# A change to a kernel

A Trainium2 kernel in raw Bass. Each change is traced through the code before it is run; then its result is given, and at the end why.

## The inputs

From the reference program:

~~~python
D_MODEL = 1024
BATCH = 1
SEQ = 512
DEPTH = 2
HEAD_DIM = 64
ROPE_THETA = 10000.0
Q_BLOCK = 128
A_HEADS = 8
A_KV_HEADS = 2
A_WINDOW = 128
B_HEADS = 4
IDX_HEADS = 4
IDX_DIM = 64
IDX_TOPK_MAX = 256
IDX_W_SCALE = (IDX_HEADS * IDX_DIM) ** -0.5
C_HEADS = 4
C_NOPE = 64
C_ROPE = 32
C_V = 64
C_Q_RANK = 256
C_KV_RANK = 128
A_Q = A_HEADS * HEAD_DIM
A_KV = A_KV_HEADS * HEAD_DIM
B_Q = B_HEADS * HEAD_DIM
B_KV = HEAD_DIM
IDX_Q = IDX_HEADS * IDX_DIM
IN_SPLITS = (A_Q, A_KV, A_KV, B_Q, B_KV, B_KV, IDX_Q, IDX_DIM, IDX_HEADS, C_Q_RANK, C_KV_RANK, C_ROPE)
IN_COLS = A_Q + 2 * A_KV + B_Q + 2 * B_KV + IDX_Q + IDX_DIM + IDX_HEADS + C_Q_RANK + C_KV_RANK + C_ROPE
MIX_WIDTH = A_HEADS * HEAD_DIM + B_HEADS * HEAD_DIM + C_HEADS * C_V
N_EXPERTS = 16
N_GROUPS = 4
EXPERTS_PER_GROUP = N_EXPERTS // N_GROUPS
TOP_K = 2
D_EXPERT = 256
DEEPNORM_ALPHA = (2 * DEPTH) ** 0.25
DEEPNORM_BETA = (8 * DEPTH) ** -0.25
LN_EPS = 1e-5
RMS_EPS = 1e-6
N_A_LAYERS = DEPTH // 2
def setup_inputs(seed=0):
    out = dict(first_inputs(seed))
    for name, value in second_inputs(seed + 1).items():
        if name != "x":
            out[name + "_2"] = value
    return out
def setup_inputs(seed=0):
    import zlib
    import numpy as np
    out = dict(_drawn_inputs(seed))
    spreads = {}
    factors = {'attn_sinks': 6.903, 'c_q_norm_g': 8.0, 'c_kv_norm_g': 8.0}
    for name, (base, spread) in spreads.items():
        noise = np.random.default_rng([zlib.crc32(name.encode()), seed]).standard_normal(out[name].shape)
        drawn = base * np.exp(spread * noise) if base else spread * noise
        out[name] = __import__('jax').numpy.asarray(drawn.astype(out[name].dtype))
    for name, factor in factors.items():
        out[name] = (out[name] * factor).astype(out[name].dtype)
    return out
~~~

## The kernel

This version passes the check below. Parts that the changes do not touch are left out, as marked.

~~~python
from contextlib import ExitStack
import numpy as np
import concourse.bass as bass
from concourse import mybir
F32, F32R, I32 = mybir.dt.float32, mybir.dt.float32r, mybir.dt.int32
ALU = mybir.AluOpType
ACT = mybir.ActivationFunctionType
AX = mybir.AxisListType
P, T, D, L = 128, 512, 1024, 2
KD = D // P
NT = T // P
HD = 64
# ... lines 13 to 18 left out
GK = 11
# ... lines 20 to 33 left out
W_FULL, W_KR, W_VA, W_VB, W_UP, W_DOWN = KD * P, KD * 64, KD * P, KD * 68, 12 * P, GK * P
FIRST = [("head", 8), ("head", 9), ("head", 10), ("vb", 0), ("c", 0), ("c", 1), ("c", 2), ("kr", 0), ("va", 0), ("head", 4),
         ("head", 0), ("head", 1), ("head", 2), ("head", 3), ("head", 5), ("head", 6), ("head", 7), ("up", 0)]
F_SIZE = {"head": W_FULL, "c": W_FULL, "va": W_FULL, "vb": W_VB, "kr": W_KR, "up": W_UP}
# ... lines 38 to 41 left out
def build_program(nc, a, out):
    keys_dram = [nc.dram_tensor(f"keys_scratch_{n}", (P, KD * T), F32R, kind="Internal").ap() for n in ("hi", "lo")]
    with ExitStack() as ctx:
# ... lines 45 to 51 left out
        def flat(t):
            return t[:, :, :].rearrange("p k t -> p (k t)")
# ... lines 54 to 57 left out
        xs_hi = sb("xs_hi", [P, KD, T], F32R)
        at_xs_lo = cursor[0]
        xs_lo = sb("xs_lo", [P, KD, T], F32R)
# ... lines 61 to 67 left out
        sum1, sum2, sq = sb("sum1", [P, T]), sb("sum2", [P, T]), sb("squares", [P, 2, T])
        at_rstd = cursor[0]
        rstd = sb("rstd", [P, T])
        at_tmp = cursor[0]
        tmp = sb("tmp", [P, 2, T])
# ... lines 73 to 77 left out
        ngain = sb("ngain", [P, 13, KD])
# ... lines 79 to 86 left out
        nsink, cg, lng = sb("neg_sinks", [P, 8]), sb("c_gain", [P, 3]), sb("ln_gain", [P, 4, KD])
# ... lines 88 to 110 left out
        hs_hi, hs_lo = sb("h_hi", [P, GK, T], F32R), sb("h_lo", [P, GK, T], F32R)
# ... lines 112 to 147 left out
        u0, uw = sb("pool_u", [P, 16 + T]), sb("pool_sum", [P, 2, 16 + T])
# ... lines 149 to 161 left out
        w2_hi, w2_lo = sb("w_ahead_hi", [P, 2, W_FULL], F32R), sb("w_ahead_lo", [P, 2, W_FULL], F32R)
        FOUR_HI = [w2_hi[:, 0, :], w2_hi[:, 1, :], w_hi[:, 0, 0:W_FULL], w_hi[:, 1, 0:W_FULL]]
        FOUR_LO = [w2_lo[:, 0, :], w2_lo[:, 1, :], w_lo[:, 0, 0:W_FULL], w_lo[:, 1, 0:W_FULL]]
        FOUR_BANKS = (0, 1, 5, 6, 7, 4)
        AHEAD = [[F_SIZE[FIRST[q][0]] for q in range(4)], [W_FULL] * 4]
        ps = ctx.enter_context(nc.psum_tensor("ps", [P, 8, T], F32))
        STAT, RB, MB = 2, 3, 4
# ... lines 169 to 175 left out
        acc_free = [sem(f"acc_free{b}") for b in range(RING)]
        consts_made = sem("consts_made")
        tile_ready, xs_hi_done, xs_ready = sem("tile_ready"), sem("xs_hi_done"), sem("xs_ready")
        sq_ready, sq_used = sem("squares_ready"), sem("squares_used")
        x_new, x_landed = sem("x_new"), [sem(f"x_landed{s}") for s in range(2)]
# ... lines 181 to 212 left out
        hk_ready, hk_hi_done, hk_split = sem("hk_ready"), sem("hk_hi_done"), sem("hk_split")
        hk_stored, hk_landed, pos_landed = [sem(f"hk_stored{i}") for i in range(3)], sem("hk_landed"), sem("pos_landed")
        k_hi_done, k_ready = sem("k_hi_done"), sem("k_ready")
        tab_in, tab_done = sem("tab_in"), sem("tab_done")
        y_final, out_stored = sem("y_final"), sem("out_stored")
        JL, AL = N_JOBS // 2, N_ACC // 2
        SECOND = ["ffn0", "pool", "ffn1", "ffn2", "dilated", "ffn3"]
        PAIRS = {"f": 30, "p": 12, "d": 22}
        JS = {n: L * JL + sum(PAIRS[m[0]] for m in SECOND[:i]) for i, n in enumerate(SECOND)}
        AS = {n: L * AL + JS[n] - L * JL for n in SECOND}
        FILL = {"ffn0": 2 * L, "pool": 5, "pool_out": 6, "ffn1": 7, "ffn2": 8, "dilated": 9, "ffn3": 10}
        NORM = {n: 6 + i for i, n in enumerate(
# ... lines 225 to 231 stand in the diff
        COPIES = 12
        def batches():
            for qt in range(NT):
                k0 = max(qt - 1, 0)
                yield dict(sinks=True, tiles=slice(0, 4), at=qt * P, units=[
                    dict(q=heads[64 * h:64 * h + 64, t, qt * P:qt * P + P],
                         keys=[(heads[64 * h:64 * h + 64, 4, k0 * P:qt * P + P], 0)],
                         W=(qt - k0 + 1) * P, mask=mask_a[:, (0 if qt else P):2 * P], scale=0.125,
                         sink=4 * h + t, col=4 * h + t, o=P * t + 64 * h,
                         v=[va[:, b, 64 * h:64 * h + 64] for b in range(k0, qt + 1)]) for t in range(4) for h in range(2)])
            for qt in range(NT):
                yield dict(sinks=False, tiles=slice(6, 8), at=qt * P, units=[
                    dict(q=qc[0:96, h, qt * P:qt * P + P], keys=[(kc[0:96, h, 0:qt * P + P], 0)],
                         W=(qt + 1) * P, mask=mask_c[:, (3 - qt) * P:T], scale=96 ** -0.5, sink=None, col=h, o=64 * h,
                         v=[vc[:, b, 64 * h:64 * h + 64] for b in range(qt + 1)]) for h in range(4)])
            for qt in range(NT):
                yield dict(sinks=False, tiles=slice(4, 6), at=qt * P, units=[
                    dict(q=heads[64 * (h % 2):64 * (h % 2) + 64, 5 + h // 2, qt * P:qt * P + P],
                         keys=[(heads[64 * (h % 2):64 * (h % 2) + 64, 7, 0:qt * P + P], 0)],
                         W=(qt + 1) * P, mask=maskb[:, qt, 0:(qt + 1) * P], scale=0.125, sink=None, col=h, o=64 * h,
                         v=[vb[:, b, 0:64] for b in range(qt + 1)]) for h in range(4)])
        def units_d(e):
            for h in range(2):
                r = slice(64 * h, 64 * h + 64)
                for c in range(4):
                    cols = slice(c * P, c * P + P)
                    yield dict(q=[dq[r, g, cols] for g in range(3)],
                               keys=[(dq[r, 3, :], 0), (dq[r, 4, cols], T), (dq[r, 5, cols], T + P)],
                               W=T + 2 * P, mask=c, scale=0.125, sink=None,
                               v=[dv[:, b, 3 * P * e + g * P + 64 * h:3 * P * e + g * P + 64 * h + 64]
                                  for b, g in ((0, 0), (1, 0), (2, 0), (3, 0), (c, 1), (c, 2))],
# ... lines 263 to 268 stand in the diff
        UN = [dict(un, B=B, last=i == len(ba["units"]) - 1) for B, ba in enumerate(BA) for i, un in enumerate(ba["units"])]
        LAST = [n for n, un in enumerate(UN) if un["last"]]
# ... lines 271 to 273 left out
        KEY_TILES = [(0, 1, 2), (3, 4, 5), (6, 7)]
# ... lines 275 to 280 left out
        def _(sp):
            def load(jp, s, n, src):
                sp.wait_ge(w_split, 2 * jp + s + 1)
                sp.dma_start(stage[:, s, 0:n], src).then_inc(w_landed[s], 16)
            for s in range(2):
                half = slice(s * KD // 2, (s + 1) * KD // 2)
# ... lines 287 to 350 left out
            for name in SECOND:
                j = JS[name]
                if name[0] == "f":
                    n = int(name[3])
                    for g in range(2):
                        first = 1 if n + g == 0 else 0
                        with sp.Fori(first, GK) as i:
                            for s in range(2):
                                load(j + 15 * g + i, s, W_FULL, one(a["f_gu"], n * 44 + g * 22 + s + 2 * i))
                        with sp.Fori(0, 4) as i:
# ... lines 361 to 372 stand in the diff
                else:
                    def qk(p2, e):
                        with sp.Fori(0, 3) as i:
                            for s in range(2):
                                load(j + p2 * 9 + 6 * e + i, s, W_FULL, one(a["d_qk"], p2 * 12 + 6 * e + 2 * i + s))
# ... lines 378 to 391 left out
        def _(pool):
# ... lines 393 to 404 left out
            for l in range(L):
                ahead = 4 if l > 0 else 2
                pool.wait_ge(w_split, RING + 2 * l * JL + ahead)
                for i in range(ahead, 18):
                    jp, s_, n = l * JL + i // 2, i % 2, F_SIZE[FIRST[i][0]]
# ... lines 410 to 426 left out
                for st in range(STEPS):
                    pool.wait_ge(dn_hi, 2 * (l * STEPS + st) + 2)
                    nc.gpsimd.tensor_tensor(m_lo[5][:, :], dn_stage[1][:, :], m_hi[5][:, :].bitcast(F32), ALU.subtract).then_inc(dn_lo_pool, 1)
                add_up(l * 16 + 8, x)
            add_up(SQ["ffn0"])
# ... lines 432 to 434 left out
            for name in ("ffn0_out", "pool", "pool_out", "ffn1", "ffn1_out", "ffn2"):
# ... lines 436 to 444 stand in the diff
            hold(pool, acc_full, 2 * (AS["ffn2"] + 30))
            for t, d in ((ks_hi, keys_dram[0]), (ks_lo, keys_dram[1])):
                pool.dma_start(flat(t), d).then_inc(hk_landed, 16)
            add_up(SQ["dilated"])
            hold(pool, place_free, L + 3)
            pool.dma_start(flat(mask_d), a["mask_d"]).then_inc(mask_landed, 16)
# ... lines 451 to 453 left out
        def _(pe):
# ... lines 455 to 457 left out
                return pe.matmul(o, ll, rh, start=False, stop=stop)
# ... lines 459 to 468 stand in the diff
                                     xs_hi[:, k, :], xs_lo[:, k, :], k == 0, k == KD - 1)
                        if k == KD - 1:
                            last.then_inc(acc_full, 1)
            def first_four(jp, ap, fill, M3=P, meanwhile=None):
                pe.wait_ge(w_split, 2 * (jp + 1) + 2 + RING)
                for b in range(2):
                    pe.wait_ge(acc_free[b], ap + 1)
                for k in range(KD):
                    if k == KD - 1 and meanwhile is not None:
                        meanwhile()
                    pe.wait_ge(xs_ready, 8 * fill + k + 1)
# ... lines 480 to 485 left out
            def job(jp, s, ap, b, hi, lo, K=KD, M=P, waits=None, before=None, order=None, bank=None):
                begin(jp, s, ap, b)
                b = b if bank is None else bank
                for i, k in enumerate(order or range(K)):
                    if before is not None:
                        before(k)
                    if waits is not None:
                        pe.wait_ge(waits[0], waits[1] + k + 1)
                    last = three(ps[0:M, b, :], w_hi[:, s, k * M:k * M + M], w_lo[:, s, k * M:k * M + M],
                                 hi[:, k, :], lo[:, k, :], i == 0, i == K - 1)
                last.then_inc(acc_full, 1)
# ... lines 497 to 508 left out
            def norm_sums(n0, values=None):
                for m in (None, KD - 2, KD - 1):
                    if m is None:
                        pe.wait_ge(sq_used, n0 + KD)
                    else:
                        pe.wait_ge(sq_ready, n0 + m + 1)
                    for q in range(NT):
                        at = slice(q * P, q * P + P)
                        if values is not None:
                            pe.matmul(ps[:, STAT, 0:8], sum1[:, at] if m is None else values[:, m, at],
                                      pick[:, 8 * q + 32:8 * q + 40], start=m is None and q == 0, stop=False)
                        last = pe.matmul(ps[:, STAT, 0:8], sum2[:, at] if m is None else sq[:, m % 2, at],
                                         pick[:, 8 * q:8 * q + 8], start=m is None and q == 0 and values is None,
                                         stop=m == KD - 1 and q == NT - 1)
                    if m is not None:
                        last.then_inc(sq_used, 1)
# ... lines 525 to 531 left out
            def spread(n, banks):
                pe.wait_ge(rstd_ready, n + 1)
                for i, b in enumerate(banks):
                    for q in range(NT):
                        last = pe.matmul(ps[:, b, q * P:q * P + P],
                                         small[:, 4 * i + q:4 * i + q + 1].to_broadcast([P, P]), ident[:, :],
                                         start=True, stop=True)
                last.then_inc(rb_full, 1)
# ... lines 540 to 712 left out
            for l in range(L):
# ... lines 714 to 780 left out
                with_stats(l * 16, lambda m: job(j + 9 + m // 2, m % 2, c + 12 + (m + 1) // 2, 1 - m % 2, xs_hi, xs_lo,
                                                 before=mixed if m == 0 else None,
# ... lines 783 to 799 left out
                moe(l, c)
                keep_clock(4)
# ... lines 802 to 807 stand in the diff
                    job(j + 2, s, c, s, hi, lo, bank=FOUR_BANKS[4 + s])
                for s in range(2):
                    job(j + 3, s, c + 1, s, hi, lo)
            def dense(name):
                j, c, n = JS[name], AS[name], int(name[3])
                first_jobs(name, j, c)
                for g in range(2):
# ... lines 815 to 818 left out
                    if g == 0:
                        with pe.Fori(0, 4) as i:
                            for s in range(2):
                                job(j + 11 + i, s, c + 11 + i, s, hs_hi, hs_lo, K=GK, waits=h_tiles if s == 0 else None)
                with_stats(SQ[name + "_out"],
                           lambda m: job(j + 26 + m // 2, m % 2, c + 26 + m // 2, m % 2, hs_hi, hs_lo, K=GK,
                                         waits=h_tiles if m == 0 else None))
                keep_clock(3)
                spread(NORM[name + "_out"], [RB])
                keep_clock(5 if n < 3 else 0)
# ... lines 829 to 834 stand in the diff
                        job(j + 4 + g, s, c + 4 + g, s, po_hi[:, 2 * g:2 * g + 2, :], po_lo[:, 2 * g:2 * g + 2, :], K=2)
                with_stats(SQ["pool_out"], lambda m: job(j + 8 + m // 2, m % 2, c + 8 + m // 2, m % 2, xs_hi, xs_lo,
                                                         waits=(xs_ready, FILL["pool_out"] * 8) if m == 0 else None))
                keep_clock(3)
                spread(NORM["pool_out"], [RB])
                keep_clock(5)
            def dilated():
                j, c = JS["dilated"], AS["dilated"]
                def two_pairs(p2):
                    n_rope, n_unit, n_v = L * N_ROPE + p2 * 12, L * UNITS + p2 * 16, p2 * 6
                    for e in range(2):
                        jp, cp = j + p2 * 9 + 6 * e, c + p2 * 9 + 6 * e
                        if p2 + e > 0:
                            pe.wait_ge(o_split, p2 * 16 + 8 * e)
                        for i in range(6):
                            hi, lo = (xs_hi, xs_lo) if i < 3 else (ks_hi, ks_lo)
                            late = 1 if p2 + e == 0 and i in (2, 3) else 0
# ... lines 852 to 862 stand in the diff
                            if i >= 3:
                                pe.wait_ge(act_copied, L * COPIES + n_v + i - 2)
# ... lines 865 to 884 left out
        def _(act):
            copy = lambda o, i: nc.scalar.activation(o, i, ACT.Copy)
            def split(jp, s, n, free_at=None):
                act.wait_ge(w_landed[s], 16 * jp + 16)
                if free_at is not None:
                    act.wait_ge(acc_full, free_at)
                copy(w_hi[:, s, 0:n], stage[:, s, 0:n]).then_inc(w_hi_done, 1)
            def split_first(jp, q, n=W_FULL, free_at=None):
                act.wait_ge(w_landed[q % 2], 16 * (jp + q // 2) + 16)
                if free_at is not None:
                    act.wait_ge(acc_full, free_at)
                copy(FOUR_HI[q][:, 0:n], stage[:, q % 2, 0:n]).then_inc(w_hi_done, 1)
            def square(n, s, t):
                act.wait_ge(sq_used, n + 1)
                nc.scalar.activation(sq[:, s:s + 1, :], t, ACT.Square).then_inc(sq_ready, 1)
            def take_x(name):
                for m in range(KD):
                    act.wait_ge(x_new, X_NEW[name] + m + 1)
                    t, hi = x[:, m, :], xs_hi[:, m, :]
# ... lines 904 to 909 stand in the diff
                    act.wait_ge(tile_ready, 8 * f + m + 1)
                    for o in (x[:, m, :], xs_hi[:, m, :]):
                        last = nc.scalar.activation(o, norm_tile(m), ACT.Identity, bias=lng[:, g + 1, m:m + 1],
                                                    scale=lng[:, g, m:m + 1])
                    last.then_inc(xs_hi_done, 1)
            def last_layer_norm():
                f = 2 * L
# ... lines 917 to 927 stand in the diff
                    last = copy(rot[32 * h:32 * h + 32, b, :], ps[32 * (h ^ 1):32 * (h ^ 1) + 32, bank, :])
                last.then_inc(rot_ready, 1)
            def attend(l):
                c0, N = l * UNITS, len(UN)
                def exps(n):
# ... lines 933 to 938 left out
                    nc.scalar.activation(prob[:, b, 0:un["W"]], prob[:, b, 0:un["W"]], ACT.Exp, bias=nmax[:, B % 2, i:i + 1],
                                         scale=-1.0, accum_out=sums_a[:, B % 2, i:i + 1]).then_inc(p_exp, 1)
# ... lines 941 to 945 left out
                for n in range(N + 6):
                    if n + 2 < N:
                        exps(n + 2)
                    if n < N:
                        W = UN[n]["W"]
# ... lines 951 to 961 left out
            def attend_wide(U, c0, hi_of):
# ... lines 963 to 969 left out
                for n in range(N + 1):
# ... lines 971 to 976 left out
                    if n < N:
                        W = U[n]["W"]
# ... lines 979 to 990 left out
            def down_squares(n0, j1, c1, n_w, after, Y=y):
                with act.Fori(0, 3) as i:
                    for s in range(2):
                        split(j1 + i, s, n_w, 2 * (c1 + i) + s + 1)
                        act.wait_ge(acc_free[s], c1 + 2 + i)
                        square(n0 + 2 * i + s, s, Y[:, bass.ds(2 * i + s, 1), :])
                def last_square(i):
                    act.wait_ge(acc_free[i], c1 + 5)
                    square(n0 + 6 + i, i, Y[:, 6 + i:7 + i, :])
                m6, m7 = 2 * (c1 + 3) + 1, 2 * (c1 + 3) + 2
# ... lines 1001 to 1007 stand in the diff
                    split(j1 + 3, 1, W_FULL, m7)
                elif after == "ffn3":
                    last_square(0)
                    split_first(j1 + 3, 0)
# ... lines 1012 to 1023 stand in the diff
                gu0, st0 = l * 4 * STEPS, l * STEPS
                def hi(st, u):
# ... lines 1026 to 1030 left out
                    copy(parts(m_hi[u]), staged(u)).then_inc(gu_hi if u < 4 else dn_hi, 1)
# ... lines 1032 to 1087 left out
            for l in range(L):
                j, c = l * JL, l * AL
                act.preload_act_table(ACT.Exp)
                def index_relu(n):
# ... lines 1092 to 1095 left out
                    nc.scalar.activation(rl[:, n % 2, 0:(qt + 1) * P], ps[:, 6 + n % 2, 0:(qt + 1) * P], ACT.Relu,
                                         scale=1.0 / 16).then_inc(ix_relu, 1)
# ... lines 1098 to 1104 stand in the diff
                    else:
                        split(j + 9, 0, W_FULL, 2 * c + 17)
                    if l > 0 and i in (2, 3):
                        act.wait_ge(acc_free[i % 2], c + 2)
                    if kind == "head":
                        rotate(2 * c + i, i % 2, bank)
                    elif kind == "c":
                        act.wait_ge(acc_full, 2 * c + i + 1)
                        copy(cfeat[:, n, :], ps[:, bank, :]).then_inc(c_copied, 1)
                        act.drain().then_inc(acc_free[i % 2], 1)
# ... lines 1115 to 1144 left out
                for m in range(KD):
                    if m < 6:
                        split(j + 10 + m // 2, m % 2, W_FULL, 2 * (c + 12) + m + 2)
                    act.wait_ge(acc_free[1 - m % 2], c + 14 + (m + 1) // 2)
# ... lines 1149 to 1151 left out
                copy(gates_t[:, :], ps[0:E, 1, :]).then_inc(logits_copied, 1)
                act.drain().then_inc(acc_free[1], 1)
                act.wait_ge(logits_full, l + 1)
# ... lines 1155 to 1163 stand in the diff
                    layer_norm(2 * l + 2, 2)
                else:
                    last_layer_norm()
            def dense(name, after):
                j, c, n = JS[name], AS[name], int(name[3])
# ... lines 1169 to 1175 left out
                for g in range(2):
                    jg, c_g, n_g = j + 15 * g, c + 15 * g, 22 * n + GK * g
                    i0 = 2 - 2 * g
                    if name == "ffn2" and g == 0:
                        for ms in KEY_TILES:
# ... lines 1181 to 1187 stand in the diff
                    silu_pair(jg + 10, c_g + 10, n_g + 10, W_DOWN, W_DOWN)
                    if g == 0:
                        with act.Fori(0, 3) as i:
# ... lines 1191 to 1199 left out
                down_squares(SQ[name + "_out"], j + 27, c + 26, W_DOWN, after)
            dense("ffn0", "pool")
# ... lines 1202 to 1211 stand in the diff
            for m in range(8):
                n_w = 2 * P if m < 6 else W_FULL
                split(j + 5 + m // 2, m % 2, n_w, 2 * c + 8 + m + 1)
                act.wait_ge(tile_ready, 8 * (1 + 2 * L) + m + 1)
                copy(xs_hi[:, m, :], tmp[:, m % 2, :]).then_inc(xs_hi_done, 1)
# ... lines 1217 to 1224 left out
            for p2 in range(2):
                for e in range(2):
                    jp, cp = j + p2 * 9 + 6 * e, c + p2 * 9 + 6 * e
                    for i in range(6):
                        first = p2 + e == 0 and i < 2
                        if not first:
# ... lines 1231 to 1237 stand in the diff
                            copy(rot[:, i % 2, :], ps[:, i % 2, :]).then_inc(v_evacuated, 1)
                            act.drain().then_inc(acc_free[i % 2], 1)
                            split(jp + 4 + i // 2, i % 2, W_FULL, 2 * cp + 7 + i)
# ... lines 1241 to 1249 left out
        def _(v):
            V = nc.vector
            tt, ts, stt = V.tensor_tensor, V.tensor_scalar, V.scalar_tensor_tensor
            def split(jp, s, n):
                v.wait_ge(w_hi_done, 2 * jp + s + 1)
                tt(w_lo[:, s, 0:n], stage[:, s, 0:n], w_hi[:, s, 0:n].bitcast(F32), ALU.subtract).then_inc(w_split, 1)
            def split_first(jp, q, n=W_FULL):
                v.wait_ge(w_hi_done, 2 * jp + q + 1)
                tt(FOUR_LO[q][:, 0:n], stage[:, q % 2, 0:n], FOUR_HI[q][:, 0:n].bitcast(F32), ALU.subtract).then_inc(w_split, 1)
# ... lines 1259 to 1296 left out
            def norm(n, kind, n0, half=False, meanwhile=None):
                norm_columns(n, kind, n0, half)
                if meanwhile is not None:
                    meanwhile()
                hold(v, rb_full, n + 1)
            def low_part(name, m):
                v.wait_ge(xs_hi_done, 8 * FILL[name] + m + 1)
                t, hi, lo = x[:, m, :], xs_hi[:, m, :].bitcast(F32), xs_lo[:, m, :]
                if name == "dilated":
                    t, hi, lo = by_class(t), by_class(hi, True), by_class(lo, True)
# ... lines 1307 to 1319 stand in the diff
                            v.wait_ge(xs_hi_done, 8 * f + m + 1)
                            tt(xs_lo[:, m, :], x[:, m, :], xs_hi[:, m, :].bitcast(F32), ALU.subtract).then_inc(xs_ready, 1)
                    v.drain()
            def rope(a2, r, b, dst, cos, sin, bank=None):
# ... lines 1324 to 1327 left out
                tt(tmp[:, b:b + 1, :], rot[:, b:b + 1, :], sin, ALU.mult).then_inc(acc_free[b], 1)
# ... lines 1329 to 1396 left out
            def attend_wide(U, c0, hi_of, lo_of):
                N, d0 = len(U), c0 - L * UNITS
                def mask_scores(n):
# ... lines 1400 to 1403 left out
                    src = ps[:, bank:bank + 2, :].rearrange("p b t -> p (b t)")[:, 0:W]
# ... lines 1405 to 1421 left out
            def out_tile(ap, s, m, Y, add):
                v.wait_ge(acc_full, 2 * ap + s + 1)
                ym = Y[:, bass.ds(m, 1), :]
                if add:
                    tt(ym, ym, ps[:, s:s + 1, :], ALU.add).then_inc(acc_free[s], 1)
                else:
                    ts(ym, ps[:, s:s + 1, :], 1.0, None, ALU.mult).then_inc(acc_free[s], 1)
            def out_tiles(j1, c1, n_w, after, Y, add, tile=None):
                tile = tile or out_tile
                with v.Fori(0, 3) as i:
# ... lines 1432 to 1451 stand in the diff
                scores, biased, rank, chosen = rt[:, 2, :], rt[:, 3, :], rt[:, 4, :], rt[:, 5, :]
# ... lines 1453 to 1630 left out
            for l in range(L):
# ... lines 1632 to 1705 left out
                for m in range(KD):
# ... lines 1707 to 1710 left out
                    stt(x[:, m, :], x[:, m, :], ALPHA, ps[:, b, :], ALU.mult, ALU.add).then_inc(acc_free[b], 1)
                layer_norm(3 * l + 1, 2 * l + 1, x, l * 16)
                v.wait_ge(r_tanh, l + 1)
                v.wait_ge(dc_made, l + 1)
                ts(dc[:, C_UPPER:C_UPPER + P], mask_a[:, 0:P], 0.0, None, ALU.is_equal)
# ... lines 1716 to 1724 stand in the diff
                v.drain().then_inc(place_free, 1)
# ... lines 1726 to 1746 stand in the diff
            def dense(name, after):
                j, c, n = JS[name], AS[name], int(name[3])
                for i in range(2):
                    scale_gate(c + i, FOUR_BANKS[2 * i])
                    hidden(c + i, 22 * n + i, i, FOUR_BANKS[2 * i + 1])
                for g in range(2):
# ... lines 1753 to 1759 left out
                    def gate_up(i0, i1):
                        with v.Fori(i0, i1) as i:
                            hidden_tile(i)
                    if g == 0:
# ... lines 1764 to 1770 stand in the diff
                        gate_up(5, 6)
                        v.wait_ge(hk_stored[1], 32)
# ... lines 1773 to 1778 stand in the diff
                        angles()
                    split(jg + GK, 0, W_DOWN)
                    scale_gate(c_g + GK - 1)
                    split(jg + GK, 1, W_DOWN)
# ... lines 1783 to 1788 left out
                    out_tiles(jg + 12, c_g + GK, W_DOWN, after if g == 1 else "same", y, g == 1)
# ... lines 1790 to 1820 left out
            def keys_input(ms):
                for m in ms:
# ... lines 1823 to 1831 stand in the diff
            V.memset(u0[:, 0:16], 0.0)
            V.memset(uw[:, 0, 0:16], 0.0)
            V.memset(uw[:, 1, 0:16], 0.0)
# ... lines 1835 to 1845 stand in the diff
                for i in range(g + 1):
                    dst = uw[:, i % 2, :]
                    v.drain()
                    tt(dst[:, 16:16 + T], src[:, 16:16 + T], src[:, 16 - (1 << i):16 + T - (1 << i)], ALU.add)
                    src = dst
# ... lines 1851 to 1868 left out
            out_tiles(j + 9, c + 8, W_FULL, "ffn1", y, False)
# ... lines 1870 to 1874 left out
            cos, sin = dtab[:, 0:1, :], dtab[:, 1:2, :]
            q_tab = [t[:, :].rearrange("p (a t) -> p a t", a=1) for t in (sum1, sum2)]
# ... lines 1877 to 1879 left out
            for p2 in range(2):
                for e in range(2):
                    jp, cp = j + p2 * 9 + 6 * e, c + p2 * 9 + 6 * e
                    for i in range(6):
                        first = p2 + e == 0 and i < 2
# ... lines 1885 to 1891 stand in the diff
                    attend_wide(UD[e], L * UNITS + p2 * 16 + 8 * e,
                                lambda un: dm_hi[un["row"]:un["row"] + 64, bass.ds(2 * p2 + e, 1), un["at"]:un["at"] + P],
                                lambda un: dm_lo[un["row"]:un["row"] + 64, bass.ds(2 * p2 + e, 1), un["at"]:un["at"] + P])
            def back_in_order(ap, s, m, Y, add):
                v.wait_ge(acc_full, 2 * ap + s + 1)
                ts(Y[:, bass.ds(m, 1), :].rearrange("p a (i c) -> p a c i", c=4),
                   ps[:, s:s + 1, :].rearrange("p a (c i) -> p a c i", c=4), 1.0, None, ALU.mult).then_inc(acc_free[s], 1)
            out_tiles(j + 19, c + 18, 4 * P, "ffn3", yd, False, back_in_order)
# ... lines 1900 to 2003 left out
~~~

## The check

Each version is built for the chip and then run in the instruction-level simulator with its race detector on. The run must end, and the outputs must be finite and agree with the reference within bounds. A version can fail by a data race, a semaphore race, a deadlock, NaN or inf, wrong values, a read of memory that it has not written, or a refusal by the build. The simulator fills memory that was never written with NaN and refuses most reads of bytes that still belong to an earlier tile.

## Change 1, to the kernel above

~~~diff
--- before.py
+++ after.py
@@ -225,7 +225,7 @@
             ["ffn0", "ffn0_out", "pool", "pool_out", "ffn1", "ffn1_out", "ffn2", "ffn2_out",
              "dilated", "dilated_out", "ffn3", "ffn3_out"])}
         SQ = {n: 8 * (i - 6) + 32 for n, i in NORM.items()}
-        DILATED_BANKS = (4, 5)
+        PAIRED = {"pool": (5, 6), "dilated": (4, 5)}
         X_NEW = {"pool": 0, "ffn1": 8, "ffn2": 16, "dilated": 24, "ffn3": 32}
         GAIN = {"ffn0": 0, "ffn0_out": 1, "pool": 2, "pool_out": 3, "ffn1": 4, "ffn1_out": 5, "ffn2": 6,
                 "ffn2_out": 7, "dilated": 8, "dilated_out": 9, "ffn3": 10, "ffn3_out": 11, "keys": 12}
@@ -263,6 +263,10 @@
                                row=64 * h, at=c * P)
         def by_class(t, ordered=False):
             return t.rearrange("p (c i) -> p c i", c=4) if ordered else t.rearrange("p (i c) -> p c i", c=4)
+        def key_place(m):
+            if m in KEY_TILES[0]:
+                return tuple(t[:, :, :].rearrange("p a (k t) -> p (a k) t", t=T)[:, m, :] for t in (w2_hi, w2_lo))
+            return hs_hi[:, GK - KD + m, :], hs_lo[:, GK - KD + m, :]
         def norm_tile(m):
             return (tmp, rot)[m // 2 % 2][:, m % 2, :]
         BA, UD = list(batches()), [list(units_d(e)) for e in range(2)]
@@ -361,12 +365,12 @@
                             for s in range(2):
                                 load(j + 15 * g + 11 + i, s, W_DOWN, one(a["f_dn"], n * 16 + g * 8 + s + 2 * i))
                 elif name == "pool":
-                    for q in range(4):
-                        load(j + q // 2, q % 2, W_FULL, a["p_in"][q])
+                    for s in range(2):
+                        load(j, s, W_FULL, a["p_in"][s])
                     sp.wait_ge(place_free, L + 2)
                     sp.dma_start(flat(cnt), a["p_cnt"]).then_inc(late_landed, 16)
                     sp.dma_start(pgain[:, :], a["p_scale"]).then_inc(late_landed, 16)
-                    for w, n, o, i0 in (("p_in", W_FULL, 0, 2), ("p_grp", 2 * P, 4, 0), ("p_out", W_FULL, 8, 0)):
+                    for w, n, o, i0 in (("p_in", W_FULL, 0, 1), ("p_grp", 2 * P, 4, 0), ("p_out", W_FULL, 8, 0)):
                         with sp.Fori(i0, 4) as i:
                             for s in range(2):
                                 load(j + o + i, s, n, one(a[w], 2 * i + s))
@@ -436,9 +440,9 @@
                 add_up(SQ[name])
             for i, ms in enumerate(KEY_TILES):
                 hold(pool, hk_split, ms[-1] + 1)
-                for t, d in ((hs_hi, keys_dram[0]), (hs_lo, keys_dram[1])):
-                    pool.dma_start(d[:, ms[0] * T:(ms[-1] + 1) * T], t[:, GK - KD + ms[0]:GK - KD + ms[-1] + 1, :]
-                                   .rearrange("p k t -> p (k t)")).then_inc(hk_stored[i], 16)
+                for half, ahead, d in ((hs_hi, w2_hi, keys_dram[0]), (hs_lo, w2_lo, keys_dram[1])):
+                    src = flat(ahead)[:, 0:3 * T] if i == 0 else flat(half)[:, (GK - KD + ms[0]) * T:(GK - KD + ms[-1] + 1) * T]
+                    pool.dma_start(d[:, ms[0] * T:(ms[-1] + 1) * T], src).then_inc(hk_stored[i], 16)
             for i in range(len(KEY_TILES)):
                 hold(pool, hk_stored[i], 32)
             add_up(SQ["ffn2_out"])
@@ -459,10 +463,12 @@
             def begin(jp, s, ap, b):
                 pe.wait_ge(w_split, 2 * jp + s + 1 + RING)
                 pe.wait_ge(acc_free[b], ap + 1)
-            def first_pair(jp, ap, fill, banks):
+            def first_pair(jp, ap, fill, banks, meanwhile=None):
                 for s in range(2):
                     begin(jp, s, ap, s)
                 for k in range(KD):
+                    if k == KD - 1 and meanwhile is not None:
+                        meanwhile()
                     pe.wait_ge(xs_ready, 8 * fill + k + 1)
                     for s in range(2):
                         last = three(ps[:, banks[s], :], w_hi[:, s, k * P:k * P + P], w_lo[:, s, k * P:k * P + P],
@@ -802,6 +808,12 @@
                 spread(3 * l + 2, [RB, MB])
                 keep_clock(5)
             def first_jobs(name, j, c, hi=xs_hi, lo=xs_lo):
+                if name in PAIRED:
+                    first_pair(j, c, FILL[name], PAIRED[name], lambda: norm_sums(SQ[name]))
+                    spread(NORM[name], [RB])
+                    for s in range(2):
+                        job(j + 1, s, c, s, hi, lo)
+                    return
                 first_four(j, c, FILL[name], meanwhile=lambda: norm_sums(SQ[name]))
                 spread(NORM[name], [RB])
                 for s in range(2):
@@ -829,6 +841,9 @@
             def pooling():
                 j, c = JS["pool"], AS["pool"]
                 first_jobs("pool", j, c)
+                with pe.Fori(2, 4) as i:
+                    for s in range(2):
+                        job(j + i, s, c + i, s, xs_hi, xs_lo)
                 for g in range(4):
                     pe.wait_ge(k_ready, 2 * g + 2)
                     for s in range(2):
@@ -852,11 +867,10 @@
                             if i == 3:
                                 pe.wait_ge(hk_landed, 32)
                             if p2 + e + i == 0:
-                                first_pair(j, c, FILL["dilated"], DILATED_BANKS)
-                                norm_sums(SQ["dilated"])
+                                first_pair(j, c, FILL["dilated"], PAIRED["dilated"], lambda: norm_sums(SQ["dilated"]))
+                                spread(NORM["dilated"], [RB])
                             elif p2 + e > 0 or i > 1:
-                                job(jp + i // 2, i % 2, cp + i // 2 - late, i % 2, hi, lo,
-                                    before=(lambda k: spread(NORM["dilated"], [RB]) if k == 4 else None) if late and i == 2 else None)
+                                job(jp + i // 2, i % 2, cp + i // 2 - late, i % 2, hi, lo)
                         for i in range(7 if e == 0 else 0):
                             if i < 6:
                                 job(jp + 3 + i // 2, i % 2, cp + 3 + i // 2, i % 2, ks_hi, ks_lo)
@@ -904,6 +918,8 @@
                     if name == "dilated":
                         t, hi = by_class(t), by_class(hi, True)
                     nc.scalar.activation(hi, t, ACT.Identity, scale=ngain[:, GAIN[name], m:m + 1]).then_inc(xs_hi_done, 1)
+                    if name == "ffn3" and m == 0:
+                        split_first(JS[name], 3, W_FULL, 2 * AS[name])
                     square(SQ[name] + m, m % 2, x[:, m:m + 1, :])
             def layer_norm(f, g):
                 for m in range(KD):
@@ -917,11 +933,10 @@
                 for m in range(KD):
                     act.wait_ge(tile_ready, 8 * f + m + 1)
                     nc.scalar.activation(x[:, m, :], norm_tile(m), ACT.Identity, bias=lng[:, 3, m:m + 1], scale=lng[:, 2, m:m + 1])
-                    act.wait_ge(sq_used, SQ["ffn0"] + m + 1)
-                    nc.scalar.activation(sq[:, m % 2, :], norm_tile(m), ACT.Square, bias=lng[:, 3, m:m + 1],
-                                         scale=lng[:, 2, m:m + 1]).then_inc(sq_ready, 1)
                     nc.scalar.activation(xs_hi[:, m, :], norm_tile(m), ACT.Identity, bias=lng_f[:, 1, m:m + 1],
                                          scale=lng_f[:, 0, m:m + 1]).then_inc(xs_hi_done, 1)
+                    act.drain()
+                    square(SQ["ffn0"] + m, m % 2, x[:, m:m + 1, :])
             def rotate(c2, b, bank):
                 act.wait_ge(acc_full, c2 + 1)
                 for h in range(4):
@@ -1001,7 +1016,7 @@
                 if after is None:
                     last_square(0)
                     last_square(1)
-                elif after == "dilated":
+                elif after in PAIRED:
                     split(j1 + 3, 0, W_FULL, m6)
                     last_square(0)
                     last_square(1)
@@ -1012,12 +1027,11 @@
                     last_square(1)
                     split_first(j1 + 3, 1)
                     split_first(j1 + 3, 2, W_FULL, m6)
-                    split_first(j1 + 3, 3, W_FULL, m7)
                 else:
                     split_first(j1 + 3, 0)
+                    last_square(0)
                     split_first(j1 + 3, 1)
                     split_first(j1 + 3, 2, W_FULL, m6)
-                    last_square(0)
                     last_square(1)
                     split_first(j1 + 3, 3, W_FULL, m7)
             def moe(l):
@@ -1098,7 +1112,10 @@
                 for i in range(17):
                     kind, n = FIRST[i]
                     bank = FOUR_BANKS[i] if l > 0 and i < 6 else i % 2
-                    if i < 2 and l > 0:
+                    if l > 0 and i == 0:
+                        for q in (2, 3):
+                            split(j + 2, q % 2, F_SIZE[FIRST[q + 2][0]], 2 * c + q + 1)
+                    if l > 0 and i < 4:
                         pass
                     elif i + 2 < 18:
                         split(j + (i + 2) // 2, i % 2, F_SIZE[FIRST[i + 2][0]], 2 * c + i + 1)
@@ -1155,9 +1172,8 @@
                 nc.scalar.activation(rt[:, 1, :], ps[:, STAT, 0:NT * E], ACT.Tanh, scale=0.5).then_inc(r_tanh, 1)
                 moe(l)
                 for m in range(KD):
-                    if m in (1, 2, 4, 5):
-                        q = (1, 2, 4, 5).index(m)
-                        split_first(j + JL, q, AHEAD[l][q])
+                    if m < 4:
+                        split_first(j + JL, m, AHEAD[l][m])
                     act.wait_ge(acc_free[m % 2], c + 17 + m // 2 + 2)
                     square(l * 16 + 8 + m, m % 2, x[:, m:m + 1, :])
                 if l < L - 1:
@@ -1181,7 +1197,7 @@
                             silu_pair(jg + i0, c_g + i0, n_g + i0, W_FULL, W_FULL)
                             for m in ms:
                                 act.wait_ge(hk_ready, m + 1)
-                                copy(by_class(hs_hi[:, GK - KD + m, :], True), by_class(y[:, m, :])).then_inc(hk_hi_done, 1)
+                                copy(by_class(key_place(m)[0], True), by_class(y[:, m, :])).then_inc(hk_hi_done, 1)
                             i0 += 1
                     with act.Fori(i0, GK - 1) as i:
                         silu_pair(jg + i, c_g + i, n_g + i, W_FULL, W_FULL)
@@ -1202,10 +1218,10 @@
             j, c = JS["pool"], AS["pool"]
             take_x("pool")
             for s in range(2):
-                split(j + 2, s, W_FULL, 2 * (c + 1) + s + 1)
+                split(j + 1, s, W_FULL, 2 * c + s + 1)
             for m in range(8):
                 n_w = W_FULL if m < 6 else 2 * P
-                if m >= 4:
+                if m >= 2:
                     split(j + 1 + m // 2, m % 2, n_w, 2 * c + m + 1)
                 act.wait_ge(c_tile, 3 * L + m + 1)
                 copy(po_hi[:, m, :], tmp[:, m % 2, :]).then_inc(k_hi_done, 1)
@@ -1231,7 +1247,7 @@
                             split(jp + 1 + i // 2, i % 2, W_FULL, 2 * cp + i + 1)
                         if p2 + e == 0 and i in (2, 3):
                             act.wait_ge(acc_free[i % 2], cp + 2)
-                        rotate(2 * cp + i, i % 2, DILATED_BANKS[i] if first else i % 2)
+                        rotate(2 * cp + i, i % 2, PAIRED["dilated"][i] if first else i % 2)
                     for i in range(7 if e == 0 else 0):
                         if i < 6:
                             act.wait_ge(acc_full, 2 * cp + 7 + i)
@@ -1307,13 +1323,14 @@
                 stt(lo, t, ngain[:, GAIN[name], m:m + 1], hi, ALU.mult, ALU.subtract).then_inc(xs_ready, 1)
             def layer_norm(n, f, src, n0, last=False):
                 norm(n, "ln", n0)
-                for i in range(KD + 3):
+                lag = 3 if n % 3 == 1 else 2
+                for i in range(KD + lag):
                     if i < KD:
                         tt(norm_tile(i), src[:, i, :], ps[:, RB, :], ALU.mult)
                     if 1 <= i <= KD:
                         tt(norm_tile(i - 1), norm_tile(i - 1), ps[:, MB, :], ALU.add).then_inc(tile_ready, 1)
-                    if i >= 3:
-                        m = i - 3
+                    if i >= lag:
+                        m = i - lag
                         if last:
                             low_part("ffn0", m)
                         else:
@@ -1432,20 +1449,22 @@
                     for s in range(2):
                         split(j1 + i, s, n_w)
                         tile(c1 + i, s, 2 * i + s, Y, add)
-                if after in ("pool", "ffn1", "ffn2"):
-                    for q in range(3):
-                        split_first(j1 + 3, q)
-                elif after in ("dilated", "same"):
+                if after in ("ffn1", "ffn2"):
+                    split_first(j1 + 3, 0)
+                elif after == "same" or after in PAIRED:
                     split(j1 + 3, 0, W_FULL)
-                for s in range(2):
-                    tile(c1 + 3, s, 6 + s, Y, add)
-                if after == "ffn3":
+                tile(c1 + 3, 0, 6, Y, add)
+                if after in ("ffn1", "ffn2"):
+                    split_first(j1 + 3, 1)
+                    split_first(j1 + 3, 2)
+                elif after == "ffn3":
                     split_first(j1 + 3, 0)
+                tile(c1 + 3, 1, 7, Y, add)
             def rest_of_first(after):
-                if after == "dilated":
+                if after in PAIRED:
                     split(JS[after], 1, W_FULL)
                 else:
-                    for q in range(1 if after == "ffn3" else 3, 4):
+                    for q in ((1, 2) if after == "ffn3" else (3,)):
                         split_first(JS[after], q)
             def router(l):
                 v4 = lambda i: rt[:, i, :].rearrange("p (g e) -> p g e", e=TOKG)
@@ -1716,9 +1735,8 @@
                 router(l)
                 experts(l)
                 for m in range(KD):
-                    if m in (1, 2, 4, 5):
-                        q = (1, 2, 4, 5).index(m)
-                        split_first(j + JL, q, AHEAD[l][q])
+                    if m < 4:
+                        split_first(j + JL, m, AHEAD[l][m])
                     v.wait_ge(acc_full, 2 * c + 34 + m + 1)
                     stt(x[:, m, :], x[:, m, :], ALPHA, ps[:, m % 2, :], ALU.mult, ALU.add).then_inc(acc_free[m % 2], 1)
                 layer_norm(3 * l + 2, 2 * l + 2, x, l * 16 + 8, l == L - 1)
@@ -1726,21 +1744,38 @@
             def statistics(name):
                 def second_weights():
                     for s in range(2):
-                        split(JS[name] + (1 if name == "dilated" else 2), s, W_FULL)
-                if name == "dilated":
-                    second_weights()
-                norm(NORM[name], "rms", SQ[name], meanwhile=None if name == "dilated" else second_weights)
+                        split(JS[name] + (1 if name in PAIRED else 2), s, W_FULL)
+                norm(NORM[name], "rms", SQ[name], meanwhile=second_weights)
                 V.tensor_copy(rstd[:, :], ps[:, RB, :])
                 v.drain()
             def residual(name, t, half, after):
                 norm(NORM[name], "rms", SQ[name], half, (lambda: rest_of_first(after)) if after else None)
-                for m in range(KD + (3 if after else 1)):
-                    if m < KD:
-                        stt(tmp[:, m % 2, :], t[:, m, :], ngain[:, GAIN[name], m:m + 1], ps[:, RB, :], ALU.mult, ALU.mult)
-                    if 1 <= m <= KD:
-                        tt(x[:, m - 1, :], x[:, m - 1, :], tmp[:, (m - 1) % 2, :], ALU.add).then_inc(x_new if after else y_final, 1)
-                    if after and m >= 3:
-                        low_part(after, m - 3)
+                def scaled(m):
+                    stt(tmp[:, m % 2, :], t[:, m, :], ngain[:, GAIN[name], m:m + 1], ps[:, RB, :], ALU.mult, ALU.mult)
+                def added(m):
+                    tt(x[:, m, :], x[:, m, :], tmp[:, m % 2, :], ALU.add).then_inc(x_new if after else y_final, 1)
+                if after is None or after in PAIRED:
+                    for m in range(KD + (3 if after else 1)):
+                        if m < KD:
+                            scaled(m)
+                        if 1 <= m <= KD:
+                            added(m - 1)
+                        if after and m >= 3:
+                            low_part(after, m - 3)
+                        v.drain()
+                else:
+                    scaled(0)
+                    v.drain()
+                    added(0)
+                    for m in range(KD):
+                        if m < KD - 1:
+                            scaled(m + 1)
+                        if m == 0 and after == "ffn3":
+                            split_first(JS[after], 3)
+                        v.drain()
+                        low_part(after, m)
+                        if m < KD - 1:
+                            added(m + 1)
                     v.drain()
                 if after:
                     statistics(after)
@@ -1764,7 +1799,6 @@
                         hidden_tile(2, FOUR_BANKS[4:6])
                     if name == "ffn2" and g == 0:
                         keys_input(KEY_TILES[0])
-                        v.wait_ge(hk_stored[0], 32)
                         for i in (1, 2):
                             hidden_tile(2 + i)
                             keys_input(KEY_TILES[i])
@@ -1773,6 +1807,7 @@
                         gate_up(6, 9)
                         v.wait_ge(hk_stored[2], 32)
                         gate_up(9, GK - 1)
+                        v.wait_ge(hk_stored[0], 32)
                     else:
                         gate_up(3 - 3 * g, GK - 1)
                     if name == "ffn0" and g == 0:
@@ -1823,9 +1858,8 @@
                     stt(y[:, m, :], x[:, m, :], ngain[:, GAIN["keys"], m:m + 1], rstd[:, :], ALU.mult, ALU.mult).then_inc(hk_ready, 1)
                 for m in ms:
                     v.wait_ge(hk_hi_done, m + 1)
-                    k = GK - KD + m
-                    tt(by_class(hs_lo[:, k, :], True), by_class(y[:, m, :]), by_class(hs_hi[:, k, :], True).bitcast(F32),
-                       ALU.subtract).then_inc(hk_split, 1)
+                    hi, lo = key_place(m)
+                    tt(by_class(lo, True), by_class(y[:, m, :]), by_class(hi, True).bitcast(F32), ALU.subtract).then_inc(hk_split, 1)
             statistics("ffn0")
             dense("ffn0", "pool")
             j, c = JS["pool"], AS["pool"]
@@ -1835,11 +1869,11 @@
             v.wait_ge(late_landed, 32)
             for m in range(KD):
                 g = m // 2
-                if m >= 4:
+                if m >= 2:
                     split(j + 1 + m // 2, m % 2, W_FULL if m < 6 else 2 * P)
                 v.wait_ge(acc_full, 2 * c + m + 1)
                 v.drain()
-                tt(u0[:, 16:16 + T], ps[:, FOUR_BANKS[m] if m < 6 else m % 2, :], rstd[:, :], ALU.mult).then_inc(acc_free[m % 2], 1)
+                tt(u0[:, 16:16 + T], ps[:, PAIRED["pool"][m] if m < 2 else m % 2, :], rstd[:, :], ALU.mult).then_inc(acc_free[m % 2], 1)
                 if m >= 2:
                     v.wait_ge(k_hi_done, m - 1)
                 src = u0
@@ -1885,7 +1919,7 @@
                         if not first:
                             split(jp + 1 + i // 2, i % 2, W_FULL)
                         rope(2 * cp + i, L * N_ROPE + p2 * 12 + 6 * e + i, i % 2, dq[:, i:i + 1, :],
-                             *(q_tab if i < 3 else (cos, sin)), DILATED_BANKS[i] if first else None)
+                             *(q_tab if i < 3 else (cos, sin)), PAIRED["dilated"][i] if first else None)
                     for i in range(6 if e == 0 else 0):
                         split(jp + 4 + i // 2, i % 2, W_FULL)
                     v.wait_ge(mask_landed, 16)
~~~

### Trace

1. Hunks in order.
   - `PAIRED` replaces `DILATED_BANKS` and adds pool banks (5, 6).
   - `key_place` moves key tiles 0..2 to `w2_hi`/`w2_lo`.
   - SP issues two early `p_in` loads, then `Fori(1, 4)`.
   - The Pool store of key group 0 reads `w2`.
   - `first_pair` gains `meanwhile`. `first_jobs` gains a paired path. `pooling` gains a `Fori(2, 4)`. Dilated moves `norm_sums` and `spread`.
   - ACT: `split_first(…, 3)` inside `take_x("ffn3")`, square order in `last_layer_norm`, `down_squares` order, two splits hoisted in the layer loop, MoE prefetch at m=0..3, pool splits from m=2.
   - DVE: `lag`, `out_tiles`, `rest_of_first`, MoE prefetch, `statistics`, `residual`, a moved `hk_stored[0]` wait, key lows, pool banks.

2. Key places. `w2_hi` is [P, 2, 1024]. With t=512, "p a (k t) -> p (a k) t" gives four rows of 512, and m=0,1,2 cover elements 0..1535. `flat(ahead)[:, 0:3 * T]` covers the same 0..1535. Groups 1 and 2 give (3+3)*T..(3+5+1)*T and 9T..11T of `flat(half)`, which are hs tiles 6..8 and 9..10. Every shape matches.

3. Does the key write hit `w2` while PE still reads it for ffn2's first four? ACT first runs `silu_pair(jg + i0, …)` with i0 = 2. Pair 2 comes after the first four on PE, and the Trainium skill states that matmuls complete in program order. The DVE low write waits `hk_hi_done`. Ordered.

4. Who may overwrite `w2` or hs during the stores? `hk_split >= ms[-1] + 1` gates each DMA. hs 3..5 no longer hold keys, so removing the wait before `hidden_tile(3)` exposes nothing. hs 6 is written after `hk_stored[1]`, and hs 9 after `hk_stored[2]`. The next `split_first` into `w2` is the one for ffn3. The dilated transition takes the paired path in w_hi, and DVE has passed `hk_stored[0] >= 32` inside ffn2. The new location is therefore drained before its reuse.

5. Pool loads. Early loads are j, s=0,1. The loop loads j+1..j+3 with index 2i+s = 2..7. Could `place_free >= L + 2` now block load j+1? Earlier it stood ahead of load j+2, whose split was already required by `statistics("pool")` through `second_weights`. Load j+1 is now needed at that same point, so no new cycle forms.

6. Pool transition. ACT in `down_squares` splits j1+3 = JS["pool"] slot 0 at acc_full m6, does the squares, then slot 1 at m7. DVE splits slot 0, runs tiles 6 and 7, and leaves slot 1 to `rest_of_first`. The w_split values are 2j+1 and 2j+2 over RING, exactly what `begin` needs.

7. First pair of pool. Both `begin` calls need acc_free >= c+1. Banks 5 and 6 are written, raising acc_full to 2c+1 and 2c+2. At k=7 `norm_sums` waits for sq_used SQ+8 and sq_ready up to SQ+8. Those come from Pool and from ACT's `take_x`, neither of which waits for this PE job. `norm_sums` writes bank 2 only, so open accumulation groups in banks 5 and 6 keep their bits. `spread` waits rstd_ready, posted in `norm_columns` before `second_weights`. ACT's split of j+1 waits acc_full 2c+1 and 2c+2. No loop.

8. Remaining pool jobs. `job(j + 1, s, c, s)` uses banks 0 and 1 with acc_free >= c+1. DVE reads m=0 from bank 5 (acc_free[0] = c+2), m=1 from 6, m=2 from bank 0 (c+3). `job(j + 2, 0, c + 2)` needs c+3: bank 0 is empty by then. Job j+3 needs c+4, posted at m=4. The following group job j+4 needs c+5, posted at m=6. Splits: m=2 is j+2 after acc_full 2c+3, m=4 is j+3, m=7 is j+4 slot 1 with 2P. ACT and DVE agree in order and size. At m=2 DVE waits on ACT, and ACT needs only tile 1, posted already if `c_tile` is raised within its own iteration; that line is left out.

9. Dilated. `second_weights` now follows `norm_columns`. PE runs the pair with the sums inside it at k=7, then spread, then job j+1. `spread` precedes the need for these splits, and the late job still passes ap=c. Banks 4 and 5 stay. No wait turns backwards.

10. Layer norm lag. `norm_tile` has four slots. With lag 2, iteration i writes slot i%4 after iteration i-1 waited for tile i-3, which covers i-4. With lag 3 it waited for i-4 exactly. The last m is 7 in both. In iteration i tile i-2 was already posted at i-1, so ACT can serve it.

11. `last_layer_norm`: ACT writes x, then xs_hi, drains, then squares x. The drain makes x visible to the square. `norm_tile` is no longer read after `xs_hi_done`, so its release is sound.

12. Ordinary `down_squares`/`out_tiles`. ACT: 0, square 6, 1, 2 (m6), square 7, 3 (m7). DVE: 0, tile 6, 1, 2, tile 7, and 3 in `rest_of_first`. Square 6 needs tile 6, which needs only split 0. Splits 1 and 2 precede tile 7, which square 7 needs. Load q=2 needs w_split of q=0, satisfied.

13. ffn3. ACT: square 6, split 0, square 7, split 1, split 2, then split 3 in `take_x` at m=0. DVE: tile 6, split 0, tile 7, splits 1 and 2, `added(0)`, `scaled(1)`, split 3. ACT's m=0 needs x_new from `added(0)`, already issued. Its acc_full 2*AS equals the earlier m7. Load 3 needs split 1. No cycle.

14. `residual` rewrite. `scaled(m+1)` writes the other tmp slot; that slot's reader `added(m-1)` is behind a drain. `low_part(m)` and `added(m+1)` follow the drain of `added(m)` and `scaled(m+1)`. The last trip runs only `low_part(7)`. x_new rises eight times.

15. MoE prefetch. Both engines use q=m for 0..3; each load needs the split two earlier. ACT's q=0 now precedes the first acc_free wait. Would MoE storage share `w2` or `w_hi`? The allocation of `m_hi` is left out, and nothing printed shows an overlap. In the next layer the hoisted splits j+2 wait acc_full 2c+3 and 2c+4, posted by `first_four` independently of `rotate`. w_hi_done order is unchanged.

16. The riskiest new access is the key group in `w2`, closed by silu pair 2 before it and `hk_stored[0]` after it. The residual doubt is hidden MoE aliasing. The forecast is a pass.

Verdict before the run: it passes the check (chance of passing: 82 in 100).

### Result

The version passed the check. It also gave the right result on a Trainium2 chip.

## Why change 1 passed

A near version failed with a data race:

~~~text
RaceCondition: Single-core race (core 0)
READ(x_49) without proper synchronization with prior op WRITE(x_49) which is Activation instruction #1100, but this READ is only synchronized with Activation instructions through #1099.
Prior Instruction I-17075 : ACT Activation wait:S[tile_ready]>=33 out=[dt.float32@x_49_set:[[4096, 128], [1, 512]]] in=[dt.float32@tmp_59_set:[[1024, 128], [1, 512]], dt.float32@ln_gain_78_set+24:[[32, 128], [1, 1]], dt.float32@ln_gain_78_set+16:[[32, 128], [1, 1]], 0] func=ActivationFunctionType.Identity 
[cut]
~~~

From that version to this one:

~~~diff
--- before.py
+++ after.py
@@ -936,4 +936,5 @@
                     nc.scalar.activation(xs_hi[:, m, :], norm_tile(m), ACT.Identity, bias=lng_f[:, 1, m:m + 1],
                                          scale=lng_f[:, 0, m:m + 1]).then_inc(xs_hi_done, 1)
+                    act.drain()
                     square(SQ["ffn0"] + m, m % 2, x[:, m:m + 1, :])
             def rotate(c2, b, bank):
~~~

The place most easily broken is `last_layer_norm`. Before the change, ACT squared `norm_tile(m)`, which DVE had produced under `tile_ready`. Now `square(SQ["ffn0"] + m, m % 2, x[:, m:m + 1, :])` reads what ACT itself wrote two activations earlier. The waits on this path do not help: `sq_used` is raised for the squares buffers, `tile_ready` for the tile that DVE produced, and neither says anything about ACT's write of x. `act.drain()` stands between the write and the read, and orders them.

The near version differs by that drain alone. Its message names the write: `wait:S[tile_ready]>=33` is 8*4 + 0 + 1, so f = 2L = 4 and m = 0, with Identity and the `ln_gain` scale and bias. The reader's instruction is not printed. It is likely the ACT square, because the DVE reader `low_part` waits on `xs_hi_done`, raised by the later `xs_hi` activation.

The deciding rule is the message's: a read must be synchronized with the prior write, and issue order on ACT does not do that. The Trainium skill's Vector engine page supports it with a measured stale same-engine read, including one ScalarE case. It also says that one intervening DVE op removes the effect. Whether the intervening `xs_hi` activation would protect ACT on the chip was not run.

The trace in hindsight. The forecast was right. Step 11 decided it: it found the new read of x and closed it with the drain, although step 16 ranked the key group in `w2` as riskier. The passing run leaves no race or deadlock in the simulator from the hidden MoE storage of step 15, and settles the `place_free` question of step 5. Steps 7 and 9 rested on `norm_columns`, step 8 on where `c_tile` is raised, and step 15 on the `m_hi` allocation; all of these are left out.

To carry over. When a ScalarE activation is changed to read a buffer that ScalarE wrote shortly before, instead of one another engine handed over, look for a drain or a wait that covers that write; a semaphore wait whose increment does not follow that write does not order it.
